# Two-layer hybrid attention-convolution trunk with dense and mixture-of-experts feed-forward

A Trainium2 kernel in raw Bass, and a series of changes to it. Each change is traced through the code, then its result is given.

Two blocks of 128 tokens pass through two layers; each joins windowed attention to a depthwise convolution, and the feed-forward is dense in the first layer and a top-2 mixture of experts in the second. `sp` streams weight slots into the six-deep `raw` ring, `act` makes each slot's high part with `high`, `dve` the remainder with `low`, and `pe` multiplies both parts from a three-deep ring. The channels of the convolution are shared between `dve` and the pair `act` and `pool`, while `pe`, `act` and `dve` pass scores and probabilities through the eight PSUM banks. Expert rows go out to `y_slots`, with extra passes for experts holding more than 128 tokens, and are gathered back and added into `xr`. All order between engines comes from counted semaphores such as `w_high_done`, `w_low_done`, `w_used`, `p_turned` and `combined`.

## The inputs

The reference program's inputs, by name, type and shape:

~~~text
x: float32 [1, 256, 1024]
attn_norm_g: float32 [2, 1024]
w_in: float32 [2, 1024, 1792]
q_norm_g: float32 [2, 64]
k_norm_g: float32 [2, 64]
sinks: float32 [2, 8]
conv_w: float32 [2, 31, 512]
conv_b: float32 [2, 512]
conv_ln_g: float32 [2, 512]
conv_ln_b: float32 [2, 512]
w_out: float32 [2, 1024, 1024]
ffn_norm_g: float32 [2, 1024]
dense_w_gate: float32 [1, 1024, 2816]
dense_w_up: float32 [1, 1024, 2816]
dense_w_down: float32 [1, 2816, 1024]
w_router: float32 [1, 1024, 8]
moe_w_gate: float32 [1, 8, 1024, 3584]
moe_w_up: float32 [1, 8, 1024, 3584]
moe_w_down: float32 [1, 8, 3584, 1024]
~~~

## The kernel

This version passes the check below. Parts that the changes do not touch are left out, as marked.

~~~python
from contextlib import ExitStack
import concourse.bass as bass
from concourse import mybir
F32 = mybir.dt.float32
F32R = mybir.dt.float32r
I32 = mybir.dt.int32
ALU = mybir.AluOpType
ACT = mybir.ActivationFunctionType
AX = mybir.AxisListType
P = 128
WINDOW = 128
RAW_RING = 6
PART_RING = 3
SLOT = 2048
TERMS = ((0, 0), (0, 1), (1, 0))
def hybrid_trunk(nc, x, attn_norm_g, w_in, q_norm_g, k_norm_g, sinks, conv_w, conv_b, conv_ln_g,
                 conv_ln_b, w_out, ffn_norm_g, dense_w_gate, dense_w_up, dense_w_down,
                 w_router, moe_w_gate, moe_w_up, moe_w_down, out):
    _, S, D = x.shape
    L, _, IN_W = w_in.shape
    HD = q_norm_g.shape[1]
    NH = sinks.shape[1]
    TAPS, CW = conv_w.shape[1], conv_w.shape[2]
    AW = NH * HD
    KVW = (IN_W - AW - 2 * CW) // 2
    NKV = KVW // HD
    DFF = dense_w_gate.shape[2]
    NE, EFF = moe_w_gate.shape[1], moe_w_gate.shape[3]
    NB = S // P
    KC = D // P
    CC = CW // P
    HP = NH // 2
    PAD = TAPS - 1
    EPS = 1e-6
    NPRM = TAPS + 3
    assert NB == 2 and KC == 8 and CC == 4 and HD == 64 and NKV == 2 and NH == 8 and L == 2
    FRONT_SLOTS = 11
    DG = DFF // 256
    EG = EFF // 512
    S_FRONT = [0, FRONT_SLOTS + 3 * DG]
    S_DENSE = FRONT_SLOTS
    S_MOE = S_FRONT[1] + FRONT_SLOTS
    PAIR = 6 * 2 * EG
    S_OVER = S_MOE + NE * EG * 6
    OVER = 6 * EG
    def at(i, per, const):
        return const if i is None else i * per + const
    with ExitStack() as ctx:
        def sb(name, shape, dt=F32):
            return ctx.enter_context(nc.sbuf_tensor(name, shape, dt))
        def sem(name):
            return ctx.enter_context(nc.semaphore(name))
# ... lines 53 to 109 left out
        ps = ctx.enter_context(nc.psum_tensor("ps", [P, 8, 512], F32))
        MAX_OVER = (2 * S) // (P + 1)
        y_dram = nc.dram_tensor("y_slots", ((NE + MAX_OVER) * P, D), F32, kind="Internal").ap()
        zero_r = sb("zero_r", [P, P], F32R)
        CONST_LOADS = 16 * 11
        DVE_CONSTS = 5
        GATHER_AT = 3
# ... lines 117 to 129 left out
        HEAD_COLS = L * CC * NPRM
# ... lines 131 to 228 left out
        VAL, GATE = AW + 2 * KVW, AW + 2 * KVW + CW
        def passes_in_all(eng):
            eng.wait_ge(over_ready, 1)
            return eng.value_load(before_i[0:1, NE:NE + 1], min_val=0, max_val=MAX_OVER)
        def overflow_passes(eng, n_passes, one_pass):
            with eng.If(n_passes > 0):
                with eng.Fori(0, NE) as e:
                    over = eng.value_load(over_i[0:1, bass.ds(e, 1)], min_val=0, max_val=1)
                    with eng.If(over > 0):
                        m = eng.value_load(before_i[0:1, bass.ds(e, 1)], min_val=0, max_val=MAX_OVER - 1)
                        one_pass(e, m)
                eng.sem_inc(passes_ended, 1)
# ... lines 241 to 248 left out
        def _(sp):
# ... lines 250 to 277 left out
            def expert_steps(s, experts, following, i, per):
                groups = [(e, g) for e in experts for g in range(EG)]
                for n, (e, g) in enumerate(groups):
                    after = groups[n + 1] if n + 1 < len(groups) else following
                    if after is not None:
                        gate_up(s + 6 * n, *after, i, per)
                    down(s + 6 * n + (4 if after is not None else 0), e, g, i, per)
            def bcast(ap):
                return ap.partition_broadcast(P)
            def constants():
                sp.dma_start(prm[0:TAPS, :, :], conv_w.rearrange("l k c -> k l c")).then_inc(consts_loaded, 16)
                for r, v in enumerate((conv_b, conv_ln_g, conv_ln_b)):
                    sp.dma_start(prm[TAPS + r:TAPS + r + 1, :, :], v.rearrange("(o l) c -> o l c", o=1)).then_inc(consts_loaded, 16)
                for r in range(2):
                    for n, g in enumerate((q_norm_g, k_norm_g)):
                        sp.dma_start(head_rows[n * L:(n + 1) * L, r * HD:(r + 1) * HD], g).then_inc(consts_loaded, 16)
                for l in range(L):
                    sp.dma_start(sink_b[:, l, :], bcast(sinks[l])).then_inc(consts_loaded, 16)
                sp.dma_start(wr[:, :, :], w_router.rearrange("o (k p) e -> p (o k) e", p=P)).then_inc(consts_loaded, 16)
            sp.dma_start(xr[:, 0, :], x_v[:, 0, :]).then_inc(x_loaded[0], 16)
            sp.dma_start(gnorm[:, 0, :], bcast(attn_norm_g[0])).then_inc(gain_loaded[0], 16)
            sp.dma_start(xr[:, 1, :], x_v[:, 1, :]).then_inc(x_loaded[1], 16)
            front(0)
            dense_gate_up(S_DENSE, 0)
# ... lines 302 to 305 left out
            dense_down(S_DENSE + 3 * DG - 1, 2 * (DG - 1))
            sp.wait_ge(h_done, 4)
            sp.dma_start(gnorm[:, 0, :], bcast(attn_norm_g[1])).then_inc(gain_loaded[0], 16)
            front(1)
            gate_up(S_MOE, 0, 0, None, 0)
            def one_pass(e, m):
                gate_up(S_OVER, e, 0, m, OVER)
                expert_steps(S_OVER + 4, (e,), None, m, OVER)
            with sp.Fori(0, NE // 2 - 1) as i:
                expert_steps(S_MOE + 4, (i * 2, i * 2 + 1), (i * 2 + 2, 0), i, PAIR)
            expert_steps(S_MOE + 4 + (NE // 2 - 1) * PAIR, (NE - 2, NE - 1), None, None, 0)
            overflow_passes(sp, passes_in_all(sp), one_pass)
            sp.wait_ge(combined, 4)
            sp.dma_start(out_v, xr[:, :, :]).then_inc(out_stored, 16)
            sp.wait_ge(out_stored, 16)
        @block.gpsimd
        def _(pool):
            pool.sem_inc(y_free, 1)
            pool.memset(ident[:, :], 0.0).then_inc(ident_ready, 1)
            pool.wait_ge(ident_ready, 1)
            pool.affine_select(out=ident[:, :], in_=ident[:, :], compare_op=ALU.not_equal, fill=1.0, base=0,
                               pattern=[[-1, P]], channel_multiplier=1).then_inc(ident_ready, 1)
            pool.memset(tri[:, :], 1.0).then_inc(pool_consts, 1)
            pool.memset(tri8[:, :, :], 1.0).then_inc(pool_consts, 1)
            pool.iota(iota_c[:, :].bitcast(I32), pattern=[[1, P]], base=0, channel_multiplier=0).then_inc(pool_consts, 1)
            pool.iota(base_ei[:, :], pattern=[[P, NE]], base=0, channel_multiplier=0).then_inc(pool_consts, 1)
            pool.iota(ndist[:, :].bitcast(I32), pattern=[[1, 2 * P]], base=-P, channel_multiplier=-1).then_inc(pool_consts, 1)
# ... lines 333 to 335 left out
            pool.affine_select(out=tri8[:, :, :], in_=tri8[:, :, :], compare_op=ALU.is_ge, fill=0.0, base=-1,
                               pattern=[[1, NE], [-1, NE]], channel_multiplier=0).then_inc(pool_consts, 1)
            pool.tensor_copy(iota_c[:, :], iota_c[:, :].bitcast(I32)).then_inc(pool_consts, 1)
            pool.tensor_copy(base_e[:, :], base_ei[:, :]).then_inc(pool_consts, 1)
            pool.tensor_copy(ndist[:, :], ndist[:, :].bitcast(I32)).then_inc(pool_consts, 1)
# ... lines 341 to 344 left out
            pool.affine_select(out=ndist[:, :], in_=ndist[:, :], compare_op=ALU.is_ge, fill=-1e30, base=WINDOW - 1 - P,
                               pattern=[[1, 2 * P]], channel_multiplier=-1).then_inc(pool_consts, 1)
            def conv(l):
                for tap in range(1, TAPS):
                    n = TAPS * l + tap
                    pool.wait_ge(product_done, 2 * (n + 1))
                    if tap > 1:
                        pool.wait_ge(conv_pool, n - 1 - l)
                    pool.tensor_tensor(cacc[:, 2:4, :], cacc[:, 2:4, :], products[tap % 4], ALU.add).then_inc(conv_pool, 1)
                pool.wait_ge(conv_pool, (TAPS - 1) * (l + 1))
                pool.dma_start(gnorm[:, 1, :], ffn_norm_g[l].partition_broadcast(P)).then_inc(gain_loaded[1], 16)
            conv(0)
# ... lines 357 to 369 left out
            with pool.Fori(0, NE) as e:
                store(e)
            overflow_passes(pool, n_passes, lambda e, m: store(m + NE))
            pool.wait_ge(rows_ready, 1)
            pool.wait_ge(w_low_done, n_passes * OVER + S_OVER)
            pool.sem_inc(passes_ended, 1)
            for r in range(2):
                for b in range(NB):
                    pool.indirect_dma_start(out=y_rows[:, 2 * r + b, :], out_offset=None, in_=y_dram[:, :],
                                            in_offset=bass.IndirectOffsetOnAxis(ap=row_i[:, r, b:b + 1], axis=0)
                                            ).then_inc(rows_fetched[2 * r + b], 16)
        @block.scalar
        def _(act):
            def high(s, i=None, per=0):
                act.wait_ge(landed[s % RAW_RING], at(i, per // RAW_RING * 16, 16 * (s // RAW_RING + 1)))
                if s >= PART_RING:
                    act.wait_ge(w_used, at(i, per, s - PART_RING + 1))
                act.activation(w_part[0][:, s % PART_RING, :], raw[:, s % RAW_RING, :], ACT.Copy).then_inc(w_high_done, 1)
            def norm(q, slots, split=True):
                for b in range(NB):
                    if q == 0:
                        act.wait_ge(x_loaded[b], 16)
                    else:
                        act.wait_ge(x_added, 2 * (q - 1) + b + 1)
                    act.activation(h_td[:, b, :], xr[:, b, :], ACT.Square, accum_out=ss[:, q, b:b + 1]).then_inc(sq_done, 1)
                    act.wait_ge(sq_done, 2 * q + b + 1)
                    act.activation(rms[:, q, b:b + 1], ss[:, q, b:b + 1], ACT.Sqrt, scale=1.0 / D, bias=eps_t[:, :]).then_inc(rms_done, 1)
                for j in range(KC // 2):
                    if j % 2 == 0 and j // 2 < len(slots):
                        high(slots[j // 2])
                    act.wait_ge(h_turned, 4 * q + j + 1)
                    src = ps[:, j, :].rearrange("p (k t) -> p k t", k=2)
                    if split:
                        act.activation(hT[0][:, 2 * j:2 * j + 2, :], src, ACT.Copy).then_inc(hT_high_done, 1)
                    else:
                        act.activation(hT_plain[:, 2 * j:2 * j + 2, :], src, ACT.Copy).then_inc(hT_plain_done, 1)
            def multiply(l, first, end):
                for tap in range(first, end):
                    if tap > 4:
                        act.wait_ge(conv_pool, (TAPS - 1) * l + tap - 4)
                    for c in range(2, CC):
                        w = pcol[:, l, c, tap:tap + 1]
                        src = hpad[:, c, tap:tap + S]
                        if tap == 0:
                            act.activation(cacc[:, c, :], src, ACT.Identity, scale=w, bias=pcol[:, l, c, TAPS:TAPS + 1]).then_inc(product_done, 1)
                        else:
                            act.activation(products[tap % 4][:, c - 2, :], src, ACT.Copy, scale=w).then_inc(product_done, 1)
            def load_table(function):
                act.activation(warm[:, 0:1], eps_t[:, :], function)
            def front(l):
# ... lines 420 to 452 left out
                multiply(l, 11, 12)
                act.wait_ge(qk_turned, 2 * l + 2)
                act.activation(qT[:, :, :], ps[:, 4:6, :].rearrange("p a (j t) -> p (a j) t", j=2), ACT.Copy, scale=qkg[:, 0, l:l + 1]).then_inc(qkT_done, 1)
                multiply(l, 12, 16)
                high(b + 8)
                multiply(l, 16, 21)
                load_table(ACT.Exp)
                for t in range(NB):
                    if t:
                        multiply(l, 21, 26)
                    act.wait_ge(max_done, NB * l + t + 1)
                    for h in range(NH):
                        act.activation(scores[t][:, h, :], scores[t][:, h, :], ACT.Exp, bias=mx[:, t, h:h + 1],
                                       accum_out=psums[:, t, h:h + 1]).then_inc(exp_done, 1)
                multiply(l, 26, TAPS)
                high(b + 9)
                for m in range(3):
                    act.wait_ge(p_turned, 3 * l + m + 1)
                    bank = (4, 0, 2)[m]
                    act.activation(pT[:, m, :, :], ps[:, bank:bank + 2, :].rearrange("p a (h q) -> p (a h) q", h=4), ACT.Copy).then_inc(pT_done, 1)
                for t in range(NB):
                    act.wait_ge(pv_done, NB * l + t + 1)
                    act.activation(cat[0][:, 0:HP, t * P:(t + 1) * P], ps[:, 6 + t, :].rearrange("p (j q) -> p j q", j=HP), ACT.Copy).then_inc(cat_high_done, 1)
                load_table(ACT.Sqrt)
                act.wait_ge(ln_step, 2 * l + 1)
                act.activation(ln_sq, cacc[:, :, :], ACT.Square).then_inc(ln_sq_done, 1)
                act.wait_ge(ln_sum, 2 * l + 2)
                act.activation(ln_sd, ps[:, 1, 0:S], ACT.Sqrt, bias=eps_t[:, :]).then_inc(ln_sd_done, 1)
                high(b + 10)
                load_table(ACT.Silu)
                act.wait_ge(ln_step, 2 * l + 2)
                for c in range(CC):
                    act.activation(cacc[:, c, :], cacc[:, c, :], ACT.Silu, scale=pcol[:, l, c, TAPS + 1:TAPS + 2],
                                   bias=pcol[:, l, c, TAPS + 2:TAPS + 3]).then_inc(silu_c, 1)
                    if c % 2:
                        act.wait_ge(silu_c, CC * l + c + 1)
# ... lines 489 to 494 left out
            def expert_steps(s, n, e, experts, following, i, pers):
                per_s, per_n, per_e = pers
                for k in range(experts * EG):
                    last = k == experts * EG - 1 and not following
                    t = s + 6 * k
                    if not last:
                        high(t + 2, i, per_s)
                    act.wait_ge(act_turned, at(i, per_n, n + k + 1))
                    act.activation(act_part[0][:, k % 2, :], ps[:, 2, :], ACT.Copy).then_inc(act_high_done, 1)
                    if not last:
                        high(t + 3, i, per_s)
                        act.wait_ge(w_used, at(i, per_s, t + 2))
                        act.activation(silu_t, ps[:, 0, :], ACT.Silu).then_inc(silu_done, 1)
                        high(t + 4, i, per_s)
                        high(t + 5, i, per_s)
                        if k % EG == GATHER_AT and (k // EG + 1 < experts or following):
                            gather_high(i, per_e, e + k // EG + 1)
                        high(t + 6, i, per_s)
                        high(t + 7, i, per_s)
                    if k % EG == EG - 1:
                        x_ = e + k // EG
                        act.wait_ge(w_used, at(i, per_s, t + (2 if last else 6)))
                        act.wait_ge(y_free, at(i, per_e, x_ + 1))
                        act.activation(y_sb, ps[:, 4:6, :].rearrange("p a n -> p (a n)"), ACT.Copy).then_inc(y_copied, 1)
# ... lines 519 to 541 left out
            front(1)
            for j in range(2):
                high(S_MOE + j)
            norm(3, (S_MOE + 2,), split=False)
            act.wait_ge(zdiff_done, 1)
            act.activation(zt[:, :], zt[:, :], ACT.Exp).then_inc(z_done, 1)
            gather_high(None, 0, 0)
            high(S_MOE + 3)
            n_passes = passes_in_all(act)
            act.wait_ge(w_used, S_MOE + 2)
            act.activation(silu_t, ps[:, 0, :], ACT.Silu).then_inc(silu_done, 1)
            high(S_MOE + 4)
            high(S_MOE + 5)
            with act.Fori(0, NE // 2 - 1) as i:
                expert_steps(S_MOE + 4, 0, 0, 2, True, i, (PAIR, 2 * EG, 2))
# ... lines 557 to 569 left out
        def _(dve):
            steps = [0]
            def link(ins):
                steps[0] += 1
                ins.then_inc(dve_step, 1)
                dve.wait_ge(dve_step, steps[0])
            def low(s, i=None, per=0):
                dve.wait_ge(w_high_done, at(i, per, s + 1))
                r, q = s % RAW_RING, s % PART_RING
                dve.tensor_tensor(w_part[1][:, q, :], raw[:, r, :], w_part[0][:, q, :], ALU.subtract).then_inc(w_low_done, 1)
            def norm(q, slots, split=True):
                if q > 0:
                    for b in range(NB):
                        if b == 0:
                            dve.wait_ge(block0_projected, q)
                        else:
                            dve.wait_ge(w_used, (S_DENSE, S_FRONT[1], S_MOE)[q - 1])
                        dve.tensor_tensor(xr[:, b, :], xr[:, b, :], ps[:, 4 + 2 * b:6 + 2 * b, :].rearrange("p a n -> p (a n)"), ALU.add).then_inc(x_added, 1)
                for b in range(NB):
                    dve.wait_ge(rms_done, 2 * q + b + 1)
                    link(dve.reciprocal(rstd[:, q, b:b + 1], rms[:, q, b:b + 1]))
                    dve.wait_ge(gain_loaded[q % 2], 16 * (q // 2 + 1))
                    dve.scalar_tensor_tensor(out=h_td[:, b, :], in0=xr[:, b, :], scalar=rstd[:, q, b:b + 1],
                                             in1=gnorm[:, q % 2, :], op0=ALU.mult, op1=ALU.mult).then_inc(h_done, 1)
                if split:
                    for j in range(KC // 2):
                        if q == 0 and j % 2 == 0:
                            low(slots[j // 2])
                        dve.wait_ge(hT_high_done, 4 * q + j + 1)
                        dve.tensor_tensor(hT[1][:, 2 * j:2 * j + 2, :], ps[:, j, :].rearrange("p (k t) -> p k t", k=2),
                                          hT[0][:, 2 * j:2 * j + 2, :], ALU.subtract).then_inc(hT_low_done, 1)
                if q > 0:
                    for slot in slots:
                        low(slot)
            def conv(l, first, end):
                for tap in range(first, end):
                    for c in range(2):
                        n = 2 * (TAPS * l + tap) + c
                        w = pcol[:, l, c, tap:tap + 1]
                        src = hpad[:, c, tap:tap + S]
                        if tap == 0:
                            dve.tensor_scalar(cacc[:, c, :], src, w, pcol[:, l, c, TAPS:TAPS + 1],
                                              ALU.mult, ALU.add).then_inc(conv_dve, 1)
                        else:
                            dve.wait_ge(conv_dve, n - 1)
                            dve.scalar_tensor_tensor(out=cacc[:, c, :], in0=src, scalar=w, in1=cacc[:, c, :],
                                                     op0=ALU.mult, op1=ALU.add).then_inc(conv_dve, 1)
            def bias_and_max(l, t):
                n = P * (t + 1)
                dve.wait_ge(pool_consts, 12)
                dve.wait_ge(scored, NB * l + t + 1)
                banks = ps[:, 0:4, :] if t else ps[:, 6:8, :]
                raw_s = banks.rearrange("p a (h s) -> p (a h) s", s=n)
                for h in range(NH):
                    dve.scalar_tensor_tensor(out=scores[t][:, h, 0:n], in0=ndist[:, 2 * P - n:2 * P], scalar=2.0 ** (-8.0 * (h + 1) / NH),
                                             in1=raw_s[:, head_place(h), :], op0=ALU.mult, op1=ALU.add).then_inc(biased, 1)
                dve.tensor_copy(scores[t][:, :, n], sink_b[:, l, :]).then_inc(biased, 1)
                dve.wait_ge(biased, (NH + 1) * (NB * l + t + 1))
                link(dve.tensor_reduce(mx[:, t, :], scores[t], AX.X, ALU.max))
                dve.tensor_scalar(mx[:, t, :], mx[:, t, :], -1.0, None, ALU.mult).then_inc(max_done, 1)
            def normalise(l, t):
                n = P * (t + 1)
                dve.wait_ge(exp_done, NH * (NB * l + t + 1))
                link(dve.reciprocal(pinv[:, t, :], psums[:, t, :]))
                dve.tensor_tensor(scores[t][:, :, 0:n], scores[t][:, :, 0:n],
                                  pinv[:, t, :].unsqueeze(2).to_broadcast([P, NH, n]), ALU.mult).then_inc(probs_done, 1)
            def front(l):
# ... lines 637 to 644 left out
                dve.wait_ge(sig_done, l + 1)
                dve.tensor_tensor(hpad[:, :, PAD:PAD + S], ps[:, 4:6, :].rearrange("p a (c t) -> p (a c) t", c=2), sig, ALU.mult).then_inc(glu_done, 1)
                dve.wait_ge(glu_done, l + 1)
                low(b + 6)
                if l == 0:
                    dve.wait_ge(prm_turned, 1)
                    dve.tensor_copy(pcol[:, :, :, :].rearrange("p l c n -> p (l c n)"), ps[:, 3, 0:HEAD_COLS]).then_inc(prm_ready, 1)
                    dve.tensor_scalar(qkg[:, 0, :], ps[:, 3, HEAD_COLS:HEAD_COLS + L], HD ** -0.5, None, ALU.mult).then_inc(prm_ready, 1)
                    dve.tensor_copy(qkg[:, 1, :], ps[:, 3, HEAD_COLS + L:HEAD_COLS + 2 * L]).then_inc(prm_ready, 1)
                    dve.wait_ge(prm_ready, 3)
# ... lines 655 to 657 left out
                dve.wait_ge(qk_sq_done, 2 * l + 1)
                dve.tensor_reduce(qkss[:, 0:NB * NH], q_sq.rearrange("p b (h d) -> p (b h) d", d=HD), AX.X, ALU.add).then_inc(qk_ss_done, 1)
                conv(l, 5, 7)
                dve.wait_ge(qk_sq_done, 2 * l + 2)
                dve.tensor_reduce(qkss[:, NB * NH:], k_sq.rearrange("p b (h d) -> p (b h) d", d=HD), AX.X, ALU.add).then_inc(qk_ss_done, 1)
                dve.wait_ge(qk_rms_done, l + 1)
                link(dve.reciprocal(qkr[:, :], qkr[:, :]))
                kr = qkr[:, NB * NH:].rearrange("p (b g) -> p b g", b=NB).unsqueeze(3).to_broadcast([P, NB, NKV, HD])
                k_ps = ps[:, 2, :].rearrange("p (b m d) -> p b m d", b=NB, d=HD)[:, :, 0:NKV, :]
                for r in range(2):
                    dve.tensor_tensor(kdup[:, :, :, r, :], k_ps, kr, ALU.mult).then_inc(qk_ready, 1)
                q3 = q_n.rearrange("p b (h d) -> p (b h) d", d=HD)
                dve.tensor_tensor(q3, ps[:, 0:2, :].rearrange("p b (h d) -> p (b h) d", d=HD),
                                  qkr[:, 0:NB * NH].unsqueeze(2).to_broadcast([P, NB * NH, HD]), ALU.mult).then_inc(qk_ready, 1)
                conv(l, 7, 13)
                low(b + 7)
                conv(l, 13, 16)
                bias_and_max(l, 0)
                conv(l, 16, 20)
                normalise(l, 0)
                bias_and_max(l, 1)
                conv(l, 20, 24)
                normalise(l, 1)
                conv(l, 24, TAPS)
                for t in range(NB):
                    dve.wait_ge(cat_high_done, 4 * l + t + 1)
                    dve.tensor_tensor(cat[1][:, 0:HP, t * P:(t + 1) * P], ps[:, 6 + t, :].rearrange("p (j q) -> p j q", j=HP),
                                      cat[0][:, 0:HP, t * P:(t + 1) * P], ALU.subtract).then_inc(cat_low_done, 1)
                low(b + 8)
                dve.wait_ge(ln_sum, 2 * l + 1)
                dve.tensor_tensor(cacc[:, :, :], cacc[:, :, :], ps[:, 0, 0:S].unsqueeze(1).to_broadcast([P, CC, S]), ALU.subtract).then_inc(ln_step, 1)
                low(b + 9)
                dve.wait_ge(ln_sd_done, l + 1)
                link(dve.reciprocal(ln_r, ln_sd))
                dve.tensor_tensor(cacc[:, :, :], cacc[:, :, :], ln_r.unsqueeze(1).to_broadcast([P, CC, S]), ALU.mult).then_inc(ln_step, 1)
                low(b + 10)
                for c in range(0, CC, 2):
                    dve.wait_ge(cat_high_done, 4 * l + 3 + c // 2)
                    dve.tensor_tensor(cat[1][:, CC + c:CC + c + 2, :], cacc[:, c:c + 2, :], cat[0][:, CC + c:CC + c + 2, :], ALU.subtract).then_inc(cat_low_done, 1)
            def route():
                dve.wait_ge(routed, 1)
                link(dve.tensor_copy(lg[:, :, :], ps[:, 4, 0:NB * NE].rearrange("p (b e) -> p b e", b=NB)))
                mine = lg[:, :, :].unsqueeze(3).to_broadcast([P, NB, NE, NE])
                other = lg[:, :, :].unsqueeze(2).to_broadcast([P, NB, NE, NE])
                dve.tensor_tensor(cmp_a[:, :, :, :], other, mine, ALU.is_gt)
                link(dve.tensor_tensor(cmp_b[:, :, :, :], other, mine, ALU.is_equal))
                link(dve.tensor_tensor(cmp_b[:, :, :, :], cmp_b[:, :, :, :], tri8[:, :, :].unsqueeze(1).to_broadcast([P, NB, NE, NE]), ALU.mult))
                link(dve.tensor_tensor(cmp_a[:, :, :, :], cmp_a[:, :, :, :], cmp_b[:, :, :, :], ALU.add))
                link(dve.tensor_reduce(rank[:, :, :], cmp_a[:, :, :, :], AX.X, ALU.add))
                link(dve.tensor_scalar(sel[:, :, :], rank[:, :, :], 2.0, None, ALU.is_lt))
                dve.sem_inc(sel_done, 1)
                for r in range(2):
                    link(dve.tensor_scalar(selr[:, r], rank[:, :, :], float(r), None, ALU.is_equal))
                for r in range(2):
                    link(dve.tensor_tensor(tmp8[:, r], selr[:, r], lg[:, :, :], ALU.mult))
                link(dve.tensor_reduce(top_l[:, :, :], tmp8[:, :, :, :], AX.X, ALU.add))
                dve.tensor_tensor(zt[:, :], top_l[:, 1], top_l[:, 0], ALU.subtract).then_inc(zdiff_done, 1)
                dve.wait_ge(counted, 1)
                link(dve.tensor_copy(pos[:, :, :], ps[:, 5, 0:NB * NE].rearrange("p (b e) -> p b e", b=NB)))
                link(dve.scalar_tensor_tensor(out=possel[:, :, :], in0=pos[:, :, :], scalar=1.0, in1=sel[:, :, :], op0=ALU.add, op1=ALU.mult))
                link(dve.tensor_scalar(possel[:, :, :], possel[:, :, :], -1.0, None, ALU.add))
                for e0, e1 in ((0, 1), (1, NE)):
                    for b in range(NB):
                        dve.tensor_tensor(onehot[:, b, e0:e1], iota_c[:, :].unsqueeze(1).to_broadcast([P, e1 - e0, P]),
                                          possel[:, b, e0:e1].unsqueeze(2).to_broadcast([P, e1 - e0, P]), ALU.is_equal).then_inc(onehot_done, 1)
            def place():
                link(dve.tensor_scalar(over_f[:, :], ps[:, 5, NB * NE:(NB + 1) * NE], float(P), None, ALU.is_gt))
                link(dve.tensor_copy(over_i[:, :], over_f[:, :]))
                link(dve.tensor_tensor(cmp_a[:, 0], tri8[:, :, :], over_f[:, :].unsqueeze(1).to_broadcast([P, NE, NE]), ALU.mult))
                link(dve.tensor_reduce(before_f[:, 0:NE], cmp_a[:, 0], AX.X, ALU.add))
                link(dve.tensor_reduce(before_f[:, NE:NE + 1], over_f[:, :], AX.X, ALU.add))
                dve.tensor_copy(before_i[:, :], before_f[:, :]).then_inc(over_ready, 1)
                link(dve.tensor_scalar(row_d[:, :], before_f[:, 0:NE], float(P), float(P * (NE - 1)), ALU.mult, ALU.add))
                link(dve.tensor_tensor(row_d[:, :], row_d[:, :], base_e[:, :], ALU.subtract))
                for b in range(NB):
                    link(dve.scalar_tensor_tensor(out=rank[:, b], in0=pos[:, b], scalar=float(P), in1=row_d[:, :], op0=ALU.is_ge, op1=ALU.mult))
                    link(dve.tensor_tensor(pos[:, b], pos[:, b], rank[:, b], ALU.add))
                    link(dve.tensor_tensor(pos[:, b], pos[:, b], base_e[:, :], ALU.add))
                for r in range(2):
                    link(dve.tensor_tensor(tmp8[:, r], selr[:, r], pos[:, :, :], ALU.mult))
                link(dve.tensor_reduce(row_f[:, :, :], tmp8[:, :, :, :], AX.X, ALU.add))
                dve.tensor_copy(row_i[:, :, :], row_f[:, :, :]).then_inc(rows_ready, 1)
                dve.wait_ge(z_done, 1)
                link(dve.tensor_scalar(den[:, :], zt[:, :], 1.0, None, ALU.add))
                link(dve.reciprocal(top_w[:, 0], den[:, :]))
                link(dve.tensor_tensor(top_w[:, 1], zt[:, :], top_w[:, 0], ALU.mult))
# ... lines 744 to 749 left out
            def expert_steps(s, n, e, experts, following, i, pers):
                per_s, per_n, per_e = pers
                for k in range(experts * EG):
                    last = k == experts * EG - 1 and not following
                    t = s + 6 * k
                    if not last:
                        low(t + 2, i, per_s)
                    dve.wait_ge(act_high_done, at(i, per_n, DG + n + k + 1))
                    dve.tensor_tensor(act_part[1][:, k % 2, :], ps[:, 2, :], act_part[0][:, k % 2, :], ALU.subtract).then_inc(act_low_done, 1)
                    if last:
                        continue
                    low(t + 3, i, per_s)
                    low(t + 4, i, per_s)
                    low(t + 5, i, per_s)
                    if k % EG == GATHER_AT and (k // EG + 1 < experts or following):
                        gather_low(i, per_e, e + k // EG + 1)
                    dve.wait_ge(w_used, at(i, per_s, t + 4))
                    dve.wait_ge(silu_done, at(i, per_n, DG + n + k + 2))
                    dve.tensor_tensor(prod_t, ps[:, 1, :], silu_t, ALU.mult).then_inc(prod_done, 1)
                    low(t + 6, i, per_s)
                    low(t + 7, i, per_s)
            dve.memset(eps_t[:, :], EPS).then_inc(dve_consts, 1)
            dve.memset(ones[:, :], 1.0).then_inc(dve_consts, 1)
            dve.memset(mean_w[:, :], 1.0 / CW).then_inc(dve_consts, 1)
            dve.memset(hpad[:, :, 0:PAD], 0.0).then_inc(dve_consts, 1)
            dve.memset(zero_r[:, :].bitcast(F32), 0.0).then_inc(dve_consts, 1)
            front(0)
            b = S_DENSE
            low(b)
            norm(1, (b + 1, b + 2))
            low(b + 3)
            dve.wait_ge(w_used, b + 2)
            dve.wait_ge(silu_done, 1)
            dve.tensor_tensor(prod_t, ps[:, 1, :], silu_t, ALU.mult).then_inc(prod_done, 1)
            dve.wait_ge(act_high_done, 1)
            dve.tensor_tensor(act_part[1][:, 0, :], prod_t, act_part[0][:, 0, :], ALU.subtract).then_inc(act_low_done, 1)
            low(b + 4)
            with dve.Fori(0, (DG - 1) // 2) as i:
                for u in range(2):
# ... lines 789 to 792 left out
                    dve.wait_ge(act_low_done, at(i, 2, u + 1))
                    dve.tensor_tensor(prod_t, ps[:, 2 * (1 - u) + 1, :], silu_t, ALU.mult).then_inc(prod_done, 1)
                    low(t + 4, i, 6)
                    dve.wait_ge(act_high_done, at(i, 2, u + 2))
                    dve.tensor_tensor(act_part[1][:, 1 - u, :], prod_t, act_part[0][:, 1 - u, :], ALU.subtract).then_inc(act_low_done, 1)
                    low(t + 5, i, 6)
            front(1)
            low(S_MOE)
            norm(3, (S_MOE + 1,), split=False)
            route()
            low(S_MOE + 2)
            gather_low(None, 0, 0)
            low(S_MOE + 3)
            place()
            n_passes = passes_in_all(dve)
            low(S_MOE + 4)
            dve.wait_ge(w_used, S_MOE + 4)
            dve.wait_ge(silu_done, DG + 1)
            dve.tensor_tensor(prod_t, ps[:, 1, :], silu_t, ALU.mult).then_inc(prod_done, 1)
            low(S_MOE + 5)
            with dve.Fori(0, NE // 2 - 1) as i:
                expert_steps(S_MOE + 4, 0, 0, 2, True, i, (PAIR, 2 * EG, 2))
            expert_steps(S_MOE + 4 + (NE // 2 - 1) * PAIR, (NE - 2) * EG, NE - 2, 2, False, None, (0, 0, 0))
            def one_pass(e, m):
                dve.tensor_scalar(pos[:, :, :], possel[:, :, :], -float(P), None, ALU.add).then_inc(shifted, 1)
                dve.wait_ge(shifted, m + 1)
                for b in range(NB):
                    dve.tensor_tensor(onehot[:, b], iota_c[:, :].unsqueeze(1).to_broadcast([P, NE, P]),
                                      pos[:, b, :].unsqueeze(2).to_broadcast([P, NE, P]), ALU.is_equal).then_inc(onehot_done, 1)
                for j in range(3):
                    low(S_OVER + j, m, OVER)
# ... lines 824 to 826 left out
                dve.wait_ge(w_used, at(m, OVER, S_OVER + 4))
                dve.wait_ge(silu_done, at(m, EG, DG + NE * EG + 1))
                dve.tensor_tensor(prod_t, ps[:, 1, :], silu_t, ALU.mult).then_inc(prod_done, 1)
                low(S_OVER + 5, m, OVER)
                expert_steps(S_OVER + 4, NE * EG, NE, 1, False, m, (OVER, EG, 1))
            overflow_passes(dve, n_passes, one_pass)
            for r in range(2):
                for b in range(NB):
                    dve.wait_ge(rows_fetched[2 * r + b], 16)
                    if r:
                        dve.wait_ge(combined, b + 1)
                    dve.scalar_tensor_tensor(out=xr[:, b, :], in0=y_rows[:, 2 * r + b, :], scalar=top_w[:, r, b:b + 1],
                                             in1=xr[:, b, :], op0=ALU.mult, op1=ALU.add).then_inc(combined, 1)
        @block.tensor
        def _(pe):
            def mm(out_, lhsT, rhs, start, stop=False):
                return pe.matmul(out_, lhsT, rhs, start=start, stop=stop, skip_group_check=True)
            def terms(out_, tokens, tidx, weights, widx, start, stop, weights_move=True):
# ... lines 845 to 849 left out
                return last
            def slot(s, k, i=None, per=0):
                pe.wait_ge(w_low_done, at(i, per, s + 1))
                return [part_slot(0, s, k), part_slot(1, s, k)]
# ... lines 854 to 863 left out
            def front(l):
# ... lines 865 to 919 left out
                    last.then_inc(scored, 1)
                for m, (t, kb, bank) in enumerate(((0, 0, 4), (1, 0, 0), (1, 1, 2))):
                    pe.wait_ge(probs_done, NB * l + t + 1)
                    for h in range(NH):
                        last = pe.transpose(ps[:, bank + h // 4, (h % 4) * P:(h % 4 + 1) * P], scores[t][:, h, kb * P:(kb + 1) * P], ident[:, :])
                    last.then_inc(p_turned, 1)
                for t in range(NB):
                    pe.wait_ge(pT_done, 3 * l + (1, 3)[t])
                    for g in range(NKV):
                        for r in range(2):
                            h0 = g * (NH // NKV) + r
                            o = ps[r * HD:(r + 1) * HD, 6 + t, 2 * g * P:(2 * g + 2) * P]
                            for kb in range(t + 1):
                                last = mm(o, v_sb[:, kb, g * HD:(g + 1) * HD], pT[:, t + kb, h0:h0 + 3:2, :], kb == 0, kb == t)
                    last.then_inc(pv_done, 1)
                def project(j):
# ... lines 936 to 942 left out
                    last.then_inc(w_used, 1)
                pe.wait_ge(conv_dve, 2 * TAPS * (l + 1))
                pe.wait_ge(conv_pool, (TAPS - 1) * (l + 1))
                for c in range(CC):
                    last = mm(ps[:, 0, 0:S], mean_w[:, :], cacc[:, c, :], c == 0, c == CC - 1)
# ... lines 948 to 977 left out
            def gather(i, per, e, e_reg):
                for j in range(2):
                    for k in range(4):
                        for b in range(NB):
                            last = mm(ps[:, (3, 6)[j], k * P:(k + 1) * P], h_td[:, b, (4 * j + k) * P:(4 * j + k + 1) * P],
                                      onehot[:, b, e_reg, :], k == 0 and b == 0, b == 1)
                    last.then_inc(gathered, 1)
# ... lines 985 to 996 left out
            def expert_steps(s, n, e, experts, following, i, pers, e_reg):
                per_s, per_n, per_e = pers
                for k in range(experts * EG):
                    last_step = k == experts * EG - 1 and not following
                    t = s + 6 * k
                    if not last_step:
                        pe.wait_ge(silu_done, at(i, per_n, DG + n + k + 1))
                        pe.wait_ge(prod_done, at(i, per_n, DG + n + k + 1))
                        nxt = (k + 1) // EG
                        if k % EG == EG - 1:
                            pe.wait_ge(xg_low_done, at(i, 2 * per_e, 2 * (e + nxt + 1)))
                        gate_up(t, (e + nxt) % 2, i, per_s)
                        if k % EG == GATHER_AT and (k // EG + 1 < experts or following):
                            gather(i, per_e, e + k // EG + 1, e_reg(k // EG + 1))
                    pe.wait_ge(act_low_done, at(i, per_n, DG + n + k + 1))
                    if k % EG == 0:
                        pe.wait_ge(y_copied, at(i, per_e, e + k // EG + 1))
                    for j in range(2):
                        w = slot(t + (0 if last_step else 4) + j, 2, i, per_s)
                        a = [p_[:, k % 2, :].rearrange("p (f c) -> p f c", f=4) for p_ in act_part]
                        for f in range(2):
                            for hf in range(2):
                                last = terms(ps[:, 4 + hf, :], a, (slice(None), 2 * j + f, slice(None)), w, (slice(None), f, slice(hf * 512, (hf + 1) * 512)),
                                             k % EG == 0 and j == 0 and f == 0, k % EG == EG - 1 and j == 1 and f == 1)
                        last.then_inc(w_used, 1)
                    if not last_step:
                        pe.wait_ge(prod_done, at(i, per_n, DG + n + k + 2))
                        turn_act()
# ... lines 1025 to 1047 left out
            last.then_inc(routed, 1)
            pe.wait_ge(sel_done, 1)
            pe.wait_ge(pool_consts, 12)
            mm(ps[:, 5, 0:NE], tri[:, :], sel[:, 0, :], True, True)
            mm(ps[:, 5, NE:2 * NE], tri[:, :], sel[:, 1, :], False)
            mm(ps[:, 5, NE:2 * NE], ones[:, :], sel[:, 0, :], False, True)
            mm(ps[:, 5, 2 * NE:3 * NE], ones[:, :], sel[:, 0, :], False)
            mm(ps[:, 5, 2 * NE:3 * NE], ones[:, :], sel[:, 1, :], False, True).then_inc(counted, 1)
            pe.wait_ge(onehot_done, 2)
            gather(None, 0, 0, 0)
            pe.wait_ge(xg_low_done, 2)
            gate_up(S_MOE, 0, None, 0)
            pe.wait_ge(onehot_done, 4)
            n_passes = passes_in_all(pe)
            pe.wait_ge(prod_done, DG + 1)
            turn_act()
            with pe.Fori(0, NE // 2 - 1) as i:
                expert_steps(S_MOE + 4, 0, 0, 2, True, i, (PAIR, 2 * EG, 2), lambda k: i * 2 + k)
            expert_steps(S_MOE + 4 + (NE // 2 - 1) * PAIR, (NE - 2) * EG, NE - 2, 2, False, None, (0, 0, 0), lambda k: NE - 2 + k)
            def one_pass(e, m):
                pe.wait_ge(onehot_done, at(m, 2, 6))
                gather(m, 1, NE, e)
                pe.wait_ge(silu_done, at(m, EG, DG + NE * EG))
                pe.wait_ge(prod_done, at(m, EG, DG + NE * EG))
                pe.wait_ge(xg_low_done, at(m, 2, 2 * (NE + 1)))
                gate_up(S_OVER, 0, m, OVER)
                pe.wait_ge(prod_done, at(m, EG, DG + NE * EG + 1))
# ... lines 1075 to 1077 left out
_INS = ["x", "attn_norm_g", "w_in", "q_norm_g", "k_norm_g", "sinks", "conv_w", "conv_b", "conv_ln_g", "conv_ln_b", "w_out",
        "ffn_norm_g", "dense_w_gate", "dense_w_up", "dense_w_down", "w_router", "moe_w_gate", "moe_w_up", "moe_w_down"]
def kernel(**inputs):
# ... lines 1081 to 1085 left out
    for name in _INS:
        a = np.ascontiguousarray(inputs[name])
        arrays[f"in_{name}"] = a
        args.append(nc.dram_tensor(f"in_{name}", a.shape, mybir.dt.from_np(a.dtype), kind="ExternalInput").ap())
    args.append(nc.dram_tensor("out", inputs["x"].shape, F32, kind="ExternalOutput").ap())
# ... lines 1091 to 1094 left out
~~~

## The check

Each version is built for the chip and then run in the instruction-level simulator with its race detector on. The run must end, and the outputs must be finite and agree with the reference within bounds. A version can fail by a data race (a PSUM bank conflict among them), a semaphore race, a deadlock, NaN or inf, wrong values, a read of memory that it has not written, or a refusal by the build. The simulator fills memory that was never written with NaN and refuses most reads of bytes that still belong to an earlier tile.

## Change 1, to the kernel above

~~~diff
--- before.py
+++ after.py
@@ -315,9 +315,10 @@
                 expert_steps(S_MOE + 4, (i * 2, i * 2 + 1), (i * 2 + 2, 0), i, PAIR)
             expert_steps(S_MOE + 4 + (NE // 2 - 1) * PAIR, (NE - 2, NE - 1), None, None, 0)
             overflow_passes(sp, passes_in_all(sp), one_pass)
-            sp.wait_ge(combined, 4)
-            sp.dma_start(out_v, xr[:, :, :]).then_inc(out_stored, 16)
-            sp.wait_ge(out_stored, 16)
+            for t in range(NB):
+                sp.wait_ge(combined, 2 * t + 2)
+                sp.dma_start(out_v[:, t, :], xr[:, t, :]).then_inc(out_stored, 16)
+            sp.wait_ge(out_stored, 16 * NB)
         @block.gpsimd
         def _(pool):
             pool.sem_inc(y_free, 1)
@@ -373,8 +374,8 @@
             pool.wait_ge(rows_ready, 1)
             pool.wait_ge(w_low_done, n_passes * OVER + S_OVER)
             pool.sem_inc(passes_ended, 1)
-            for r in range(2):
-                for b in range(NB):
+            for b in range(NB):
+                for r in range(2):
                     pool.indirect_dma_start(out=y_rows[:, 2 * r + b, :], out_offset=None, in_=y_dram[:, :],
                                             in_offset=bass.IndirectOffsetOnAxis(ap=row_i[:, r, b:b + 1], axis=0)
                                             ).then_inc(rows_fetched[2 * r + b], 16)
@@ -464,15 +465,16 @@
                     for h in range(NH):
                         act.activation(scores[t][:, h, :], scores[t][:, h, :], ACT.Exp, bias=mx[:, t, h:h + 1],
                                        accum_out=psums[:, t, h:h + 1]).then_inc(exp_done, 1)
-                multiply(l, 26, TAPS)
-                high(b + 9)
                 for m in range(3):
                     act.wait_ge(p_turned, 3 * l + m + 1)
                     bank = (4, 0, 2)[m]
                     act.activation(pT[:, m, :, :], ps[:, bank:bank + 2, :].rearrange("p a (h q) -> p (a h) q", h=4), ACT.Copy).then_inc(pT_done, 1)
+                    if m == 0:
+                        multiply(l, 26, TAPS)
                 for t in range(NB):
                     act.wait_ge(pv_done, NB * l + t + 1)
                     act.activation(cat[0][:, 0:HP, t * P:(t + 1) * P], ps[:, 6 + t, :].rearrange("p (j q) -> p j q", j=HP), ACT.Copy).then_inc(cat_high_done, 1)
+                high(b + 9)
                 load_table(ACT.Sqrt)
                 act.wait_ge(ln_step, 2 * l + 1)
                 act.activation(ln_sq, cacc[:, :, :], ACT.Square).then_inc(ln_sq_done, 1)
@@ -805,10 +807,10 @@
             low(S_MOE + 3)
             place()
             n_passes = passes_in_all(dve)
-            low(S_MOE + 4)
             dve.wait_ge(w_used, S_MOE + 4)
             dve.wait_ge(silu_done, DG + 1)
             dve.tensor_tensor(prod_t, ps[:, 1, :], silu_t, ALU.mult).then_inc(prod_done, 1)
+            low(S_MOE + 4)
             low(S_MOE + 5)
             with dve.Fori(0, NE // 2 - 1) as i:
                 expert_steps(S_MOE + 4, 0, 0, 2, True, i, (PAIR, 2 * EG, 2))
~~~

This change stores the output one block at a time, swaps the loops around the row fetches, and moves `high(b + 9)`, `multiply(l, 26, TAPS)` and `low(S_MOE + 4)` later. Two things are to be checked: whether `combined` at `2 * t + 2` means both additions into `xr[:, t, :]` have finished, and whether the moved `high(b + 9)` comes before everything that waits for its `w_high_done`.

In `dve`'s closing loops `r` is the outer variable and `b` the inner one, and the diff leaves them so. The additions run as (r, b) = (0, 0), (0, 1), (1, 0), (1, 1), each raising `combined` by 1. A count of 2 means that each block holds its first expert row; the second addition into `xr[:, 0, :]` is the one that makes the count 3. On `sp`, t = 0 waits for `2 * t + 2`, which is 2, and then stores `xr[:, 0, :]`. The (1, 0) addition waits only for `rows_fetched[2]` and `combined` at 1, so it may still write the block that the transfer is reading. For t = 1 the wait is 4, which covers everything.

`low(b + 9)` waits for the moved `high(b + 9)`. On `dve` it follows both `cat_high_done` waits and the first `ln_step`. On `act` both `cat` copies precede `high(b + 9)`, and the `ln_step` wait follows it, so no circle forms. The unordered read of `xr` remains: a data race.

Verdict: it fails with a data race.

Result: the version failed with a data race.

~~~text
RaceCondition: Single-core race (core 0)
READ(xr) without proper synchronization with prior op WRITE(xr) which is DVE instruction #831, but this READ is only synchronized with DVE instructions through #830. The current op is SDMA packets on HWDGE queue of SP (qSPDynamicHW) engines 0,1,2,3,4,5,6,7,8,9,10,11,12,13,14,15 (#406 on engine 0).
Prior Instruction I-5088 : DVE TensorScalarPtr wait:S[combined]>=1 out=[dt.float32@xr_set:[[2048, 128], [1, 1024]]] in=[dt.float32@raw_set+4096:[[12288, 128], [1, 1024]], dt.float32@top_w_set+2:[[4, 128], [1, 1]], dt.float32@xr_set:[[2048, 128], [1, 1024]]] op0=AluOpType.mult reverse0=False op1=AluOpType.add reverse1=False apply_transpose=False is_tensor_scalar_addr=False is_scalar_tensor_tensor=True is_tensor_tensor_scan=False negate_second_output=False  update:S[combined]++1
[cut]
~~~

## Change 2, to the kernel above

This one passes the check and is taken as given; a later change starts from it.

~~~diff
--- before.py
+++ after.py
@@ -456,16 +456,16 @@
                 multiply(l, 12, 16)
                 high(b + 8)
                 multiply(l, 16, 21)
-                load_table(ACT.Exp)
+                high(b + 9)
+                multiply(l, 21, 23)
                 for t in range(NB):
                     if t:
-                        multiply(l, 21, 26)
+                        multiply(l, 23, 27)
                     act.wait_ge(max_done, NB * l + t + 1)
                     for h in range(NH):
                         act.activation(scores[t][:, h, :], scores[t][:, h, :], ACT.Exp, bias=mx[:, t, h:h + 1],
                                        accum_out=psums[:, t, h:h + 1]).then_inc(exp_done, 1)
-                multiply(l, 26, TAPS)
-                high(b + 9)
+                multiply(l, 27, TAPS)
                 for m in range(3):
                     act.wait_ge(p_turned, 3 * l + m + 1)
                     bank = (4, 0, 2)[m]
@@ -545,9 +545,9 @@
             norm(3, (S_MOE + 2,), split=False)
             act.wait_ge(zdiff_done, 1)
             act.activation(zt[:, :], zt[:, :], ACT.Exp).then_inc(z_done, 1)
+            n_passes = passes_in_all(act)
             gather_high(None, 0, 0)
             high(S_MOE + 3)
-            n_passes = passes_in_all(act)
             act.wait_ge(w_used, S_MOE + 2)
             act.activation(silu_t, ps[:, 0, :], ACT.Silu).then_inc(silu_done, 1)
             high(S_MOE + 4)
@@ -578,29 +578,27 @@
                 r, q = s % RAW_RING, s % PART_RING
                 dve.tensor_tensor(w_part[1][:, q, :], raw[:, r, :], w_part[0][:, q, :], ALU.subtract).then_inc(w_low_done, 1)
             def norm(q, slots, split=True):
-                if q > 0:
-                    for b in range(NB):
+                for b in range(NB):
+                    if q > 0:
                         if b == 0:
                             dve.wait_ge(block0_projected, q)
                         else:
                             dve.wait_ge(w_used, (S_DENSE, S_FRONT[1], S_MOE)[q - 1])
                         dve.tensor_tensor(xr[:, b, :], xr[:, b, :], ps[:, 4 + 2 * b:6 + 2 * b, :].rearrange("p a n -> p (a n)"), ALU.add).then_inc(x_added, 1)
-                for b in range(NB):
                     dve.wait_ge(rms_done, 2 * q + b + 1)
                     link(dve.reciprocal(rstd[:, q, b:b + 1], rms[:, q, b:b + 1]))
                     dve.wait_ge(gain_loaded[q % 2], 16 * (q // 2 + 1))
                     dve.scalar_tensor_tensor(out=h_td[:, b, :], in0=xr[:, b, :], scalar=rstd[:, q, b:b + 1],
                                              in1=gnorm[:, q % 2, :], op0=ALU.mult, op1=ALU.mult).then_inc(h_done, 1)
+                for slot in (() if split else slots):
+                    low(slot)
                 if split:
                     for j in range(KC // 2):
-                        if q == 0 and j % 2 == 0:
+                        if j % 2 == 0 and j // 2 < len(slots):
                             low(slots[j // 2])
                         dve.wait_ge(hT_high_done, 4 * q + j + 1)
                         dve.tensor_tensor(hT[1][:, 2 * j:2 * j + 2, :], ps[:, j, :].rearrange("p (k t) -> p k t", k=2),
                                           hT[0][:, 2 * j:2 * j + 2, :], ALU.subtract).then_inc(hT_low_done, 1)
-                if q > 0:
-                    for slot in slots:
-                        low(slot)
             def conv(l, first, end):
                 for tap in range(first, end):
                     for c in range(2):
@@ -716,11 +714,9 @@
                 link(dve.tensor_copy(pos[:, :, :], ps[:, 5, 0:NB * NE].rearrange("p (b e) -> p b e", b=NB)))
                 link(dve.scalar_tensor_tensor(out=possel[:, :, :], in0=pos[:, :, :], scalar=1.0, in1=sel[:, :, :], op0=ALU.add, op1=ALU.mult))
                 link(dve.tensor_scalar(possel[:, :, :], possel[:, :, :], -1.0, None, ALU.add))
-                for e0, e1 in ((0, 1), (1, NE)):
-                    for b in range(NB):
-                        dve.tensor_tensor(onehot[:, b, e0:e1], iota_c[:, :].unsqueeze(1).to_broadcast([P, e1 - e0, P]),
-                                          possel[:, b, e0:e1].unsqueeze(2).to_broadcast([P, e1 - e0, P]), ALU.is_equal).then_inc(onehot_done, 1)
-            def place():
+                for b in range(NB):
+                    dve.tensor_tensor(onehot[:, b], iota_c[:, :].unsqueeze(1).to_broadcast([P, NE, P]),
+                                      possel[:, b, :].unsqueeze(2).to_broadcast([P, NE, P]), ALU.is_equal).then_inc(onehot_done, 1)
                 link(dve.tensor_scalar(over_f[:, :], ps[:, 5, NB * NE:(NB + 1) * NE], float(P), None, ALU.is_gt))
                 link(dve.tensor_copy(over_i[:, :], over_f[:, :]))
                 link(dve.tensor_tensor(cmp_a[:, 0], tri8[:, :, :], over_f[:, :].unsqueeze(1).to_broadcast([P, NE, NE]), ALU.mult))
@@ -776,7 +772,8 @@
             front(0)
             b = S_DENSE
             low(b)
-            norm(1, (b + 1, b + 2))
+            low(b + 1)
+            norm(1, (b + 2,))
             low(b + 3)
             dve.wait_ge(w_used, b + 2)
             dve.wait_ge(silu_done, 1)
@@ -798,13 +795,12 @@
                     low(t + 5, i, 6)
             front(1)
             low(S_MOE)
-            norm(3, (S_MOE + 1,), split=False)
+            low(S_MOE + 1)
+            norm(3, (S_MOE + 2,), split=False)
             route()
-            low(S_MOE + 2)
+            n_passes = passes_in_all(dve)
             gather_low(None, 0, 0)
             low(S_MOE + 3)
-            place()
-            n_passes = passes_in_all(dve)
             low(S_MOE + 4)
             dve.wait_ge(w_used, S_MOE + 4)
             dve.wait_ge(silu_done, DG + 1)
@@ -1056,16 +1052,15 @@
             pe.wait_ge(onehot_done, 2)
             gather(None, 0, 0, 0)
             pe.wait_ge(xg_low_done, 2)
+            n_passes = passes_in_all(pe)
             gate_up(S_MOE, 0, None, 0)
-            pe.wait_ge(onehot_done, 4)
-            n_passes = passes_in_all(pe)
             pe.wait_ge(prod_done, DG + 1)
             turn_act()
             with pe.Fori(0, NE // 2 - 1) as i:
                 expert_steps(S_MOE + 4, 0, 0, 2, True, i, (PAIR, 2 * EG, 2), lambda k: i * 2 + k)
             expert_steps(S_MOE + 4 + (NE // 2 - 1) * PAIR, (NE - 2) * EG, NE - 2, 2, False, None, (0, 0, 0), lambda k: NE - 2 + k)
             def one_pass(e, m):
-                pe.wait_ge(onehot_done, at(m, 2, 6))
+                pe.wait_ge(onehot_done, at(m, 2, 4))
                 gather(m, 1, NE, e)
                 pe.wait_ge(silu_done, at(m, EG, DG + NE * EG))
                 pe.wait_ge(prod_done, at(m, EG, DG + NE * EG))
~~~

## Change 3, on top of change 2

~~~diff
--- before.py
+++ after.py
@@ -672,8 +672,8 @@
                 conv(l, 13, 16)
                 bias_and_max(l, 0)
                 conv(l, 16, 20)
+                bias_and_max(l, 1)
                 normalise(l, 0)
-                bias_and_max(l, 1)
                 conv(l, 20, 24)
                 normalise(l, 1)
                 conv(l, 24, TAPS)
@@ -695,17 +695,17 @@
             def route():
                 dve.wait_ge(routed, 1)
                 link(dve.tensor_copy(lg[:, :, :], ps[:, 4, 0:NB * NE].rearrange("p (b e) -> p b e", b=NB)))
-                mine = lg[:, :, :].unsqueeze(3).to_broadcast([P, NB, NE, NE])
-                other = lg[:, :, :].unsqueeze(2).to_broadcast([P, NB, NE, NE])
-                dve.tensor_tensor(cmp_a[:, :, :, :], other, mine, ALU.is_gt)
-                link(dve.tensor_tensor(cmp_b[:, :, :, :], other, mine, ALU.is_equal))
-                link(dve.tensor_tensor(cmp_b[:, :, :, :], cmp_b[:, :, :, :], tri8[:, :, :].unsqueeze(1).to_broadcast([P, NB, NE, NE]), ALU.mult))
-                link(dve.tensor_tensor(cmp_a[:, :, :, :], cmp_a[:, :, :, :], cmp_b[:, :, :, :], ALU.add))
+                for b in range(NB):
+                    mine = lg[:, b, :].unsqueeze(2).to_broadcast([P, NE, NE])
+                    other = lg[:, b, :].unsqueeze(1).to_broadcast([P, NE, NE])
+                    link(dve.tensor_tensor(cmp_a[:, b], other, mine, ALU.is_gt))
+                    link(dve.tensor_tensor(cmp_b[:, b], other, mine, ALU.is_equal))
+                    link(dve.tensor_tensor(cmp_b[:, b], cmp_b[:, b], tri8[:, :, :], ALU.mult))
+                    link(dve.tensor_tensor(cmp_a[:, b], cmp_a[:, b], cmp_b[:, b], ALU.add))
                 link(dve.tensor_reduce(rank[:, :, :], cmp_a[:, :, :, :], AX.X, ALU.add))
-                link(dve.tensor_scalar(sel[:, :, :], rank[:, :, :], 2.0, None, ALU.is_lt))
-                dve.sem_inc(sel_done, 1)
                 for r in range(2):
                     link(dve.tensor_scalar(selr[:, r], rank[:, :, :], float(r), None, ALU.is_equal))
+                dve.tensor_tensor(sel[:, :, :], selr[:, 0], selr[:, 1], ALU.add).then_inc(sel_done, 1)
                 for r in range(2):
                     link(dve.tensor_tensor(tmp8[:, r], selr[:, r], lg[:, :, :], ALU.mult))
                 link(dve.tensor_reduce(top_l[:, :, :], tmp8[:, :, :, :], AX.X, ALU.add))
~~~

This change runs `bias_and_max(l, 1)` before `normalise(l, 0)`, compares router logits block by block, and forms `sel` as the sum of the two `selr` masks. Two things are to be checked: whether `scored` for the second block can arrive without `probs_done` of the first, and whether `sel`, written without `link`, is complete before `pe` and the `possel` step read it.

On `pe`, the loop that ends in `last.then_inc(scored, 1)` stands ahead of the loop over `m`, which opens with the `probs_done` wait. `bias_and_max` asks for `scored` at 2l + 1 and 2l + 2, both raised in that earlier loop. On `act`, block 0's Exp needs `max_done` at 2l + 1 only, so `exp_done` reaches 8(2l + 1) and `normalise(l, 0)` passes. Meanwhile `bias_and_max(l, 1)` reads banks 0 to 3 and writes `scores[1]` and `mx[:, 1, :]`, while Exp works on `scores[0]`. `pe` transposes probabilities into banks 0 to 3 only after `probs_done` at 2l + 2, raised later by `normalise(l, 1)`. This place holds.

Both `selr` masks are linked before the sum reads them. `sel_done` is attached to the sum itself, and the Trainium skill's PSUM page says such an update fires on completion, so `pe` sees a whole `sel`. `possel` follows `dve.wait_ge(counted, 1)`, raised by a matmul behind `pe`'s `sel_done` wait. Ranks are counts, so equal to 0 or equal to 1 is the same mask as below 2.

Verdict: it passes the check.

Result: the version passed the check.

## Change 4, on top of change 3

~~~diff
--- before.py
+++ after.py
@@ -669,22 +669,21 @@
                                   qkr[:, 0:NB * NH].unsqueeze(2).to_broadcast([P, NB * NH, HD]), ALU.mult).then_inc(qk_ready, 1)
                 conv(l, 7, 13)
                 low(b + 7)
-                conv(l, 13, 16)
                 bias_and_max(l, 0)
-                conv(l, 16, 20)
                 bias_and_max(l, 1)
                 normalise(l, 0)
-                conv(l, 20, 24)
+                conv(l, 13, 18)
                 normalise(l, 1)
-                conv(l, 24, TAPS)
+                low(b + 8)
+                conv(l, 18, TAPS)
                 for t in range(NB):
                     dve.wait_ge(cat_high_done, 4 * l + t + 1)
                     dve.tensor_tensor(cat[1][:, 0:HP, t * P:(t + 1) * P], ps[:, 6 + t, :].rearrange("p (j q) -> p j q", j=HP),
                                       cat[0][:, 0:HP, t * P:(t + 1) * P], ALU.subtract).then_inc(cat_low_done, 1)
-                low(b + 8)
                 dve.wait_ge(ln_sum, 2 * l + 1)
                 dve.tensor_tensor(cacc[:, :, :], cacc[:, :, :], ps[:, 0, 0:S].unsqueeze(1).to_broadcast([P, CC, S]), ALU.subtract).then_inc(ln_step, 1)
                 low(b + 9)
+                low(b + 10)
                 dve.wait_ge(ln_sd_done, l + 1)
                 link(dve.reciprocal(ln_r, ln_sd))
                 dve.tensor_tensor(cacc[:, :, :], cacc[:, :, :], ln_r.unsqueeze(1).to_broadcast([P, CC, S]), ALU.mult).then_inc(ln_step, 1)
~~~

This change moves taps 13 onward of `dve`'s `conv` behind both `bias_and_max` calls and `normalise(l, 0)`, moves `low(b + 8)` earlier, and calls `low(b + 10)` ahead of the `ln_sd_done` wait. Two things are to be checked: whether `act` can reach `high(b + 10)` while `dve` has yet to raise the second `ln_step`, and whether `scored` and `exp_done` can arrive without the `conv_dve` counts now raised later.

After `ln_sd_done`, `act` calls `high(b + 10)`, then `load_table(ACT.Silu)`, and only then waits for `ln_step` at 2l + 2. So the added `low(b + 10)` is released before the second `ln_step`. `pe` waits for `conv_dve` behind the value matmuls, and `multiply` waits on `conv_pool`, which `pool` raises from `act`'s products. `scored` and `exp_done` therefore need no late tap from `dve`. Both places hold.

The third place is the line after the second `ln_step`. The kernel has `low(b + 10)` there; the hunk ends just above it and leaves it in place, so `front` calls it twice. In the first layer this is slot 10, in `raw[:, 4, :]`. The first call takes `w_low_done` to 11: slot 10 is read out, and the ring entry passes to slot 16, since 16 % 6 = 4. The second call waits only for `w_high_done` at 11, long met, and reads `raw[:, 4, :]` with nothing to order it against slot 16's transfer: a data race.

Its surplus count would also let `slot(14)` pass unsplit, but only once this racing read has completed.

Verdict: it fails with a data race.

Result: the version failed with a data race.

~~~text
RaceCondition: Single-core race (core 0)
READ(raw) without proper synchronization with prior op WRITE(raw) that updates landed4 to 48, but this READ only waited on landed4 >= 32. The prior op is SDMA packets on HWDGE queue of SP (qSPDynamicHW) engines 0,1,2,3,4,5,6,7,8,9,10,11,12,13,14,15 (#30 on engine 0).
Prior Instruction I-128 :  SP DMACopy out=[dt.float32@raw_set+8192:[[12288, 128], [256, 8], [1, 256]], R64[SP_bcreg0_lo:SP_bcreg0_hi]] in=[dt.float32@in_dense_w_gate_set:R[SP_tmp_126][[2816, 128], [360448, 8], [1, 256]], R64[SP_bcreg0_lo:SP_bcreg0_hi]] queue=qSPDynamicHW mode=Copy oob_is_err=True cce_op=AluOpType.bypass single_packet=False ant_dge_precooked=True  update:S[landed4]+=16
[cut]
~~~
